# A change to a kernel

A Trainium2 kernel in raw Bass. Each change is traced through the code before it is run; then its result is given, and at the end why.

## The inputs

From the reference program:

~~~python
D_MODEL = 1024
BATCH = 1
SEQ = 256
DEPTH = 2
MEM_LEN = 256
CONV_CH = D_MODEL // 4
CONV_WIDTH = 31
CONV_PAD = (CONV_WIDTH - 1) // 2
DIFF_HEADS = 4
DIFF_W = D_MODEL // 2
DIFF_DV = DIFF_W // DIFF_HEADS
DIFF_DH = DIFF_DV // 2
DIFF_QK_W = DIFF_HEADS * 2 * DIFF_DH
MEM_HEADS = 4
MEM_W = D_MODEL // 4
MEM_DH = MEM_W // MEM_HEADS
MIX_W = CONV_CH + DIFF_W + MEM_W
IN_W = 2 * CONV_CH + 2 * DIFF_QK_W + DIFF_W + MEM_W
D_FF = 4 * D_MODEL
N_BUCKETS = 32
MAX_DISTANCE = 128
Q_BLOCK = 128
ALPHA = (2.0 * DEPTH) ** 0.25
BETA = (8.0 * DEPTH) ** -0.25
LN_EPS = 1e-5
DEPTH_2 = 1
CHUNK = 64
EPS = 1e-6
ATTN_HEADS = 16
HEAD_DIM = 64
Q_RANK = 256
KV_RANK = 128
IDX_HEADS = 16
IDX_DIM = 64
TOPK_MAX = 256
NUM_BUCKETS = 32
D_INNER = 2 * D_MODEL
SSD_HEADDIM = 64
SSD_HEADS = D_INNER // SSD_HEADDIM
SSD_GROUPS = 8
D_STATE = 128
CONV_W = 4
CONV_DIM = D_INNER + 2 * SSD_GROUPS * D_STATE
D_FF_2 = -(-8 * D_MODEL // (3 * 256)) * 256
IN_COLS = int(sum(IN_SIZES))
def setup_inputs(seed=0):
    out = dict(first_inputs(seed))
    for name, value in second_inputs(seed + 1).items():
        if name != "x":
            out[name + "_2"] = value
    return out
def setup_inputs(seed=0):
    import zlib
    import numpy as np
    out = dict(_drawn_inputs(seed))
    spreads = {}
    factors = {'conv_b': 7.12,
     'conv_ln_g': 8.0,
     'conv_ln_b': 8.0,
     'lambda_q1': 3.715,
     'lambda_k1': 3.048,
     'lambda_q2': 4.105,
     'lambda_k2': 4.213,
     'diff_norm_g': 8.0,
     'post_norm_mix_2': 3.797,
     'pre_norm_ffn_2': 2.833,
     'post_norm_ffn_2': 4.113,
     'q_norm_2': 5.859,
     'kv_norm_2': 8.0,
     'rel_bias_2': 4.253,
     'kidx_norm_2': 6.589,
     'conv_b_2': 8.0,
     'd_skip_2': 3.568,
     'ssd_norm_2': 4.002}
    for name, (base, spread) in spreads.items():
        noise = np.random.default_rng([zlib.crc32(name.encode()), seed]).standard_normal(out[name].shape)
        drawn = base * np.exp(spread * noise) if base else spread * noise
        out[name] = __import__('jax').numpy.asarray(drawn.astype(out[name].dtype))
    for name, factor in factors.items():
        out[name] = (out[name] * factor).astype(out[name].dtype)
    return out
~~~

## The kernel

This version passes the check below. Parts that the changes do not touch are left out, as marked.

~~~python
from contextlib import ExitStack
import numpy as np
import concourse.bass as bass
from concourse import mybir
ALU = mybir.AluOpType
ACT = mybir.ActivationFunctionType
F32 = mybir.dt.float32
I32 = mybir.dt.int32
X = mybir.AxisListType.X
P = 128
T = 256
TT = T // P
D = 1024
DC = D // P
DEPTH = 2
FF = 4 * D
FC = FF // P
TAPS = 31
PAD = TAPS // 2
ALPHA = (2.0 * DEPTH) ** 0.25
LN_EPS = 1e-5
RMS_EPS = 1e-6
RING = 3
ACCS = 4
# ... lines 25 to 35 stand in the diff
LAYER_ROWS = {"b_in": (0, 18), "conv_b": (18, 2), "conv_ln_g": (20, 2), "conv_ln_b": (22, 2), "b_out": (24, 8),
              "ln1_g": (32, 8), "ln1_b": (40, 8), "ln2_g": (48, 8), "ln2_b": (56, 8), "diff_norm_g": (64, 1),
              "conv_w": (65, 62)}
SHARED_ROWS = {"emb_ln_g": (0, 8), "emb_ln_b": (8, 8), "ada_b_2": (16, 48), "pre_norm_mix_2": (64, 8),
               "post_norm_mix_2": (72, 8), "pre_norm_ffn_2": (80, 8), "post_norm_ffn_2": (88, 8),
               "q_norm_2": (96, 2), "kv_norm_2": (98, 1), "ssd_norm_2": (99, 16), "c_2": (115, 8)}
def layer_units():
# ... lines 43 to 55 stand in the diff
SSD_GROUPS = 8
INNER = 2 * D
FF2 = 2816
FC2 = FF2 // P
TOPK = 64
STEPS2 = 16
# ... lines 62 to 65 left out
COL_Z, COL_XBC, COL_DT, COL_GA, COL_GB = 464, 2512, 6608, 6640, 7664
def block_units():
    def cols(name, first, n, kn=8):
        return [[(name, 0, kn, c, UCOLS, 0)] for c in range(first, first + n, UCOLS)]
    units = [[("w_in_2", 0, 8, 0, COL_Z, 0)], [("w_uq_2", 0, 2, 0, 2048, 0)], [("w_qidx_2", 0, 2, 0, 1024, 0)]]
# ... lines 71 to 80 left out
def arrived(n):
    before = 16 * DEPTH * LAYER_UNITS // RING
    return before + 16 * sum(len(BLOCK_UNITS[m]) for m in range(n % RING, n + 1, RING))
class Steps:
# ... lines 85 to 90 left out
        self.before, self.layer, self.n = self.n, layer, self.n
# ... lines 92 to 99 left out
    def link(self, ins):
        self.mark(ins)
        self.sync()
def build(nc, a, out, stop=None):
    with ExitStack() as ctx:
        def sb(name, shape, dt=F32):
            return ctx.enter_context(nc.sbuf_tensor(name, shape, dt))
        def sem(name):
            return ctx.enter_context(nc.semaphore(name))
        ring = sb("ring", [P, RING, UROWS, UCOLS])
        ident = sb("ident", [P, P])
        sumcol = sb("sumcol", [P, 1])
# ... lines 112 to 119 left out
        ysq = sb("ysq", [P, DC, T])
        st = sb("st", [P, 2, T])
        stw = sb("stw", [P, 2, T])
        hid = sb("hid", [P, FC, T])
        big = sb("big", [P, 32, T])
# ... lines 125 to 127 left out
        mid = sb("mid", [P, 24, T])
# ... lines 129 to 135 left out
        work = sb("work", [P, 14, T])
        lg, pr, at = [work[:, 4 * i:4 * i + 4, :].rearrange("p (a b) t -> p a b t", a=2) for i in range(3)]
        osq = work[:, 12, :]
        pt = sb("pt", [P, 2, 4, P])
# ... lines 140 to 189 left out
        silc = sb("silc", [P, 2, DC])
# ... lines 191 to 195 left out
        lpr = hid[:, 26, :].rearrange("p (i d) -> p i d", i=2)
        le = sb("le", [P, 2, 2, DEPTH])
        oneh = hid[0:32, 28:30, :].rearrange("p a b -> p (a b)")
        tab1 = sb("tab1", [32, 4])
        bn = sb("bn", [P, TT, 2, 6])
        mv = sb("mv", [P, TT, 2])
        rs0 = sb("rs0", [P, TT])
        xtok = hid[:, 0:8, :].rearrange("p a b -> p (a b)").rearrange("p (t d) -> p t d", t=TT)
        mtok = hid[:, 8:16, :].rearrange("p a b -> p (a b)").rearrange("p (t d) -> p t d", t=TT)
        offs = hid[:, 16:24, :].rearrange("p a b -> p (a b)").rearrange("p (h j) -> p h j", h=4)
        strips = nc.dram_tensor("strips", (4 * P * 2 * T + T,), F32).ap()
# ... lines 207 to 213 stand in the diff
        used = sem("used")
        filled = sem("filled")
        drained = sem("drained")
        act_seq, dve_seq = sem("act_seq"), sem("dve_seq")
        silc_exp = sem("silc_exp")
        ada_summed, ada_full, ada_back = sem("ada_summed"), sem("ada_full"), sem("ada_back")
        xnorm, xnorm_exp = sem("xnorm"), sem("xnorm_exp")
        le_ready, zeroed = sem("le_ready"), sem("zeroed")
        x_ready = sem("x_ready")
        e_ready, u_ready = sem("e_ready"), sem("u_ready")
        lam_exp, lam_in = sem("lam_exp"), sem("lam_in")
        cur_ready = sem("cur_ready")
        s_full, s_free = sem("s_full"), sem("s_free")
        nm_ready, exp_done, at_ready = sem("nm_ready"), sem("exp_done"), sem("at_ready")
        t_full, pt_ready = sem("t_full"), sem("pt_ready")
        o_full, o_drained = sem("o_full"), sem("o_drained")
        h_ready, xtok_ready = sem("h_ready"), sem("xtok_ready")
        osq_ready, rms_ready, mix_ready = sem("osq_ready"), sem("rms_ready"), sem("mix_ready")
        conv_done, cstat, csub, csq_ready, cnorm, cexp = map(sem, (
            "conv_done", "cstat", "csub", "csq_ready", "cnorm", "cexp"))
# ... lines 234 to 239 stand in the diff
        i_full, i_free, relu_ready, relu_used = map(sem, ("i_full", "i_free", "relu_ready", "relu_used"))
        pre_used, silu_done = sem("pre_used"), sem("silu_done")
        dt_sum, dt_exp, dt_log, da_ready = map(sem, ("dt_sum", "dt_exp", "dt_log", "da_ready"))
        cb_full, cb_free, ab_full, d_ready, dexp_ready, m_ready = map(sem, (
            "cb_full", "cb_free", "ab_full", "d_ready", "dexp_ready", "m_ready"))
        gate_used, ys_ready, zy_ready, zsq_ready, gy_ready, mix2_ready = map(sem, (
            "gate_used", "ys_ready", "zy_ready", "zsq_ready", "gy_ready", "mix2_ready"))
        xres_ready, hf_ready, fin_ready, msq_ready = map(sem, ("xres_ready", "hf_ready", "fin_ready", "msq_ready"))
        units = layer_units()
        block = ctx.enter_context(nc.Block())
# ... lines 250 to 253 left out
        def _(sp):
            sp.sem_inc(used, RING)
# ... lines 256 to 281 left out
            for n, parts in enumerate(BLOCK_UNITS):
# ... lines 283 to 285 left out
                for name, k0, kn, c0, cn, at_col in parts:
                    if name == "w_uv_2":
                        sp.dma_start(flat[:, 0:1024].rearrange("p (h d) -> p h d", d=64),
                                     a[name].rearrange("h c d -> c h d")).then_inc(loaded[s], 16)
                        continue
                    src = a[name][k0 * P:(k0 + kn) * P, c0:c0 + cn].rearrange("(k p) n -> p k n", p=P)
                    dst = ring[:, s, 0:kn, at_col:at_col + cn] if cn <= UCOLS else flat[:, 0:kn * cn].rearrange("p (k n) -> p k n", n=cn)
                    sp.dma_start(dst, src).then_inc(loaded[s], 16)
# ... lines 294 to 298 left out
        def _(pool):
            for dst, name in ((tri, "k_tri"), (lo, "k_lo"), (diff, "k_diff"), (tab2, "rel_bias_2")):
                pool.dma_start(dst[:, :], a[name]).then_inc(consts2_in, 16)
# ... lines 302 to 306 left out
            for g in range(4):
                pool.dma_start(posk[32 * g:32 * g + 32, :], positions[:, 64 * g:64 * g + 64].broadcast_to([32, 64])).then_inc(pos_in, 16)
            pool.dma_start(posq, positions.broadcast_to([P, T])).then_inc(pos_in, 16)
            for t in range(TT):
                pool.dma_start(post[:, t:t + 1], positions[:, t * P:(t + 1) * P].rearrange("o p -> p o")).then_inc(pos_in, 16)
            pool.wait_ge(drained, ACCS + 8)
            pool.dma_start(strips[0:4 * P * 2 * T].rearrange("(h p j) -> p h j", p=P, h=4), offs).then_inc(bias_out, 16)
            pool.wait_ge(bias_out, 16)
            for h in range(4):
                for t in range(TT):
# ... lines 317 to 328 stand in the diff
                else:
                    src = a[name].rearrange("l (r p) -> r l p", p=P)
                act.dma_start(prow[r:r + n, 0:DEPTH, :], src).then_inc(small_in, 16)
            bank = [0]
            def full():
                act.wait_ge(filled, steps.layer * LAYER_ACCS + bank[0] + 1)
                bank[0] += 1
                return acc[(bank[0] - 1) % ACCS]
            act.preload_act_table_set("natural_log_exp_and_others")
            for j in range(4):
                b = full()
                act.activation(memT[:, 2 * j:2 * j + 2, :], b[:, :, :], ACT.Copy).then_inc(drained, 1)
# ... lines 341 to 343 left out
            for h in range(4):
                b = full()
                act.activation(offs[:, h, :], b[:, :, :], ACT.Copy).then_inc(drained, 1)
# ... lines 347 to 350 left out
            act.activation(pcol[:, 0:2, 0:127], b[:, :, 0:127], ACT.Copy).then_inc(drained, 1)
            for i, n in ((2, 123), (3, 128), (4, 33)):
                b = full()
                act.activation(pcol[:, i, 0:n], b[:, 0, 0:n], ACT.Copy).then_inc(drained, 1)
            act.wait_ge(drained, ACCS + 10)
            act.activation(silc[:, 0, :], pcol[:, 2, 115:123], ACT.Exp, scale=-1.0).then_inc(silc_exp, 1)
# ... lines 357 to 369 left out
            def weights_back(i, n):
                act.wait_ge(t_full, l * STEPS + i + 1)
                act.activation(pt[:, i % 2, 0:n, :], ptb[:, 0:n, :], ACT.Copy).then_inc(pt_ready, 1)
            def output_back(i):
                act.wait_ge(o_full, l * STEPS + i + 1)
                h, t = i // 2, i % 2
                dst = mixed[:, 2 + h, t * P:(t + 1) * P]
# ... lines 377 to 380 left out
                ins.then_inc(o_drained, 1)
                if i < DIFF_STEPS and t == 1:
                    act.wait_ge(o_drained, l * STEPS + i + 2)
                    act.activation(osq, mixed[:, 2 + h, :], ACT.Square).then_inc(osq_ready, 1)
            def slot(k):
# ... lines 386 to 389 left out
                if 0 <= k - 2 < STEPS:
                    output_back(k - 2)
            def norm_out(g0, b0, count):
                for c in range(DC):
                    act.wait_ge(yn_ready, count + c // 2 + 1)
                    act.activation(x[:, c, :], y[:, c, :], ACT.Identity, scale=pc[:, g0 + c:g0 + c + 1],
                                   bias=pc[:, b0 + c:b0 + c + 1]).then_inc(x_ready, 1)
            def statistics(which):
                b = full()
                act.activation(st[:, :, :], b[:, :, :], ACT.Copy).then_inc(drained, 1)
                act.wait_ge(var_ready, 2 * l + which + 1)
# ... lines 401 to 407 stand in the diff
                bank[0] = 0
                def full():
                    act.wait_ge(filled, l * LAYER_ACCS + HEAD_ACCS + bank[0] + 1)
                    bank[0] += 1
                    return acc[(bank[0] - 1) % ACCS]
                def biased(dst, src, col):
                    return act.activation(dst, src, ACT.Identity, bias=pc[:, col:col + 1])
                b = full()
                for j, half in enumerate((slice(0, 64), slice(64, 128))):
                    ins = act.activation(kz[half, j, 4:6, :], b[half, :, :], ACT.Copy)
                ins.then_inc(drained, 1)
                b = full()
                act.activation(vm, b[:, :, :], ACT.Copy).then_inc(drained, 1)
# ... lines 421 to 424 left out
                ins.then_inc(drained, 1)
# ... lines 426 to 428 left out
                ins.then_inc(drained, 1)
                for j in range(2):
# ... lines 431 to 433 left out
                    ins.then_inc(drained, 1)
# ... lines 435 to 441 left out
                for k in range(STEPS + 2):
# ... lines 443 to 449 left out
                    elif k in (4, 6, 8, 10):
                        h = (k - 4) // 2
                        b = full()
                        act.activation(rst[:, h % 2, :], b[:, 0, :], ACT.Ln, bias=LN_EPS).then_inc(drained, 1)
                        act.wait_ge(drained, l * LAYER_ACCS + HEAD_ACCS + ACCS + bank[0])
                        act.activation(rst[:, h % 2, :], rst[:, h % 2, :], ACT.Exp, scale=-0.5).then_inc(rms_ready, 1)
                    if k == 5:
                        b = full()
                        act.activation(cst[:, 0, :], b[:, 0, :], ACT.Copy).then_inc(drained, 1)
                    if k == 6:
                        act.wait_ge(csub, l + 1)
                        act.activation(csq, cy, ACT.Square).then_inc(csq_ready, 1)
                    if k == 7:
                        b = full()
                        act.activation(cst[:, 1, :], b[:, 0, :], ACT.Ln, bias=LN_EPS).then_inc(drained, 1)
                        act.wait_ge(drained, l * LAYER_ACCS + HEAD_ACCS + ACCS + bank[0])
# ... lines 466 to 474 left out
                for j in range(4):
                    b = full()
                    for i in range(2):
                        ins = biased(y[:, 2 * j + i, :], b[:, i, :], 24 + 2 * j + i)
                    ins.then_inc(drained, 1)
                for j in range(4):
# ... lines 481 to 497 stand in the diff
                assert bank[0] == LAYER_ACCS
                steps.end_layers()
            l = DEPTH
            bank[0] = 0
            DONE = HEAD_ACCS + ACCS + DEPTH * LAYER_ACCS
            def copied(dst, src, func=ACT.Copy, **more):
                act.activation(dst, src, func, **more).then_inc(drained, 1)
            def own_drain():
                act.wait_ge(drained, DONE + bank[0])
# ... lines 507 to 511 left out
            def modulated(first, gain, shift):
                for c in range(DC):
                    act.wait_ge(yn_ready, first + c // 2 + 1)
                    act.activation(y[:, c, :], y[:, c, :], ACT.Identity, scale=mcol[:, gain, c:c + 1],
                                   bias=mod2[:, shift + c:shift + c + 1]).then_inc(h2_ready, 1)
            act.wait_ge(x_ready, 4 + 16 * DEPTH)
            act.wait_ge(consts2_in, 16 * 8)
            act.activation(expa[:, :], per_head[:, 1, :], ACT.Exp).then_inc(dt_exp, 1)
            for j in range(4):
                act.activation(ysq[:, 2 * j:2 * j + 2, :], x[:, 2 * j:2 * j + 2, :], ACT.Square).then_inc(xsq_ready, 1)
# ... lines 522 to 526 left out
            act.activation(latsq[0], ql, ACT.Square).then_inc(lat_sq, 1)
# ... lines 528 to 541 left out
            for ci in range(8):
                for t in range(TT):
                    b = full()
                    dst = bias2[:, t, :, :].rearrange("p h (g s) -> p s g h", g=4)[:, 8 * ci:8 * ci + 8]
# ... lines 546 to 634 left out
            for j in range(4):
                copied(y[:, 2 * j:2 * j + 2, :], full()[:, :, :])
                own_drain()
                act.activation(hid[:, 2 * j:2 * j + 2, :], y[:, 2 * j:2 * j + 2, :], ACT.Square).then_inc(msq_ready, 1)
            inverse_rms()
            for j in range(4):
                act.wait_ge(xres_ready, 2 * j + 2)
                act.activation(hid[:, 8 + 2 * j:10 + 2 * j, :], x[:, 2 * j:2 * j + 2, :], ACT.Square).then_inc(xsq_ready, 1)
# ... lines 643 to 651 left out
            for j in range(4):
                copied(y[:, 2 * j:2 * j + 2, :], full()[:, :, :])
                own_drain()
                act.activation(ysq[:, 2 * j:2 * j + 2, :], y[:, 2 * j:2 * j + 2, :], ACT.Square).then_inc(msq_ready, 1)
            inverse_rms()
            for t in range(TT):
                for j in range(2):
                    b = full()
                    act.activation(otok[:, t, 512 * j:512 * j + 512], b[:, :, :].rearrange("p a b -> p (a b)"), ACT.Copy)\
                        .then_inc(out_ready, 1)
        @block.vector
        def _(dve):
# ... lines 664 to 669 stand in the diff
            dve.memset(pre[:, :, :, :], 0.0)
            dve.wait_ge(x_in, 16)
            for t in range(TT):
                for j in range(2):
                    steps.mark(dve.bn_stats(bn[:, t, j, :], xtok[:, t, 512 * j:512 * j + 512]))
            steps.sync()
# ... lines 676 to 679 left out
            for t in range(TT):
                ts(xtok[:, t, :], xtok[:, t, :], mv[:, t, 0:1], rs0[:, t:t + 1], ALU.subtract, ALU.mult).then_inc(xtok_ready, 1)
# ... lines 682 to 697 left out
            def logits(i):
                dve.wait_ge(s_full, l * STEPS + i + 1)
# ... lines 700 to 705 left out
                dve.wait_ge(s_free, l * STEPS + i + 3)
                dve.tensor_reduce(nm[:, i % 2, :], lg[:, i % 2, :, :], X, ALU.max, negate=True).then_inc(nm_ready, 1)
            def attention(i, diff=False):
                dve.wait_ge(exp_done, l * STEPS + i + 1)
                s = i % 2
                steps.link(dve.reciprocal(rz[:, s, :], zz[:, s, :]))
                if diff:
                    steps.link(tt(rz[:, s, 1:2], rz[:, s, 1:2], lc[:, 0:1], ALU.mult))
                    steps.link(ts(at[:, s, 0, :], pr[:, s, 0, :], rz[:, s, 0:1], None, ALU.mult))
                    stt(at[:, s, 0, :], pr[:, s, 1, :], rz[:, s, 1:2], at[:, s, 0, :], ALU.mult, ALU.add)\
                        .then_inc(at_ready, 1)
                else:
# ... lines 718 to 723 stand in the diff
                dve.wait_ge(drained, value)
                pair = slice(2 * j, 2 * j + 2)
                stt(y[:, pair, :], x[:, pair, :], ALPHA, y[:, pair, :], ALU.mult, ALU.add).then_inc(y_ready, 1)
            def normalise(which, drained_value):
                dve.wait_ge(drained, drained_value)
                steps.link(tt(stw[:, 0, :], st[:, 0, :], st[:, 0, :], ALU.mult))
                tt(stw[:, 0, :], st[:, 1, :], stw[:, 0, :], ALU.subtract).then_inc(var_ready, 1)
                def centred(j):
                    pair = slice(2 * j, 2 * j + 2)
                    steps.mark(tt(y[:, pair, :], y[:, pair, :], over(st[:, 0, :], 2), ALU.subtract))
                centred(0)
                for j in range(4):
                    if j + 1 < 4:
                        centred(j + 1)
                    if j == 0:
                        dve.wait_ge(rstd_ready, 2 * l + which + 1)
# ... lines 740 to 745 stand in the diff
            steps.mark(dve.tensor_copy(thr[:, :], posk[:, :]))
            steps.sync()
            steps.mark(ts(thr[:, :], thr[:, :], lo[:, 0:1], None, ALU.subtract))
            steps.mark(ts(posq, posq, 6, None, ALU.arith_shift_right))
            steps.mark(ts(post[:, :], post[:, :], 6, None, ALU.arith_shift_right))
            steps.sync()
            steps.link(dve.tensor_copy(postf[:, :], post[:, :]))
            for t in range(TT):
                steps.mark(ts(adm[:, t, :], posq, postf[:, t:t + 1], None, ALU.is_le))
            for i in range(2):
                half = slice(64 * i, 64 * i + 64)
                steps.mark(dve.tensor_copy(dskip[half, :], per_head[half, 2, :].rearrange("p (c i) -> p c i", i=2)[:, :, i]))
            dve.wait_ge(bias_in, 16 * 8)
            with dve.Fori(0, DEPTH) as l:
                steps.begin_layers(l)
                done = l * LAYER_ACCS + HEAD_ACCS + ACCS
                dve.wait_ge(x_ready, 16 * l + 4)
                dve.wait_ge(drained, done - 0)
# ... lines 764 to 769 left out
                ts(lcol[:, 6:7], pc[:, 64:65], lc[:, 2:3], None, ALU.mult).then_inc(cur_ready, 1)
                dve.wait_ge(drained, done + 4)
# ... lines 772 to 785 left out
                for k in range(STEPS + 1):
# ... lines 787 to 790 left out
                    if k in (5, 7, 9, 11):
                        h = (k - 5) // 2
                        dve.wait_ge(rms_ready, 4 * l + h + 1)
                        stt(mixed[:, 2 + h, :], mixed[:, 2 + h, :], lcol[:, 6:7], rst[:, h % 2, :], ALU.mult, ALU.mult)\
                            .then_inc(mix_ready, 1)
                    if k == 5:
                        dve.wait_ge(drained, done + 14)
                        tt(cy, cy, over(cst[:, 0, :], 2), ALU.subtract).then_inc(csub, 1)
                    if k == 8:
                        dve.wait_ge(cstat, l + 1)
                        tt(cy, cy, over(cst[:, 1, :], 2), ALU.mult).then_inc(cnorm, 1)
                    if k == STEPS:
                        dve.wait_ge(cexp, l + 1)
# ... lines 804 to 825 stand in the diff
            def bank_out(n):
                dve.wait_ge(drained, DONE + n)
            def times_rstd(dst, src, count):
                dve.wait_ge(rstd_ready, 2 * DEPTH + count)
                for j in range(4):
                    pair = slice(2 * j, 2 * j + 2)
                    tt(dst[:, pair, :], src[:, pair, :], over(stw[:, 1, :], 2), ALU.mult).then_inc(yn_ready, 1)
            dve.wait_ge(ada_back, DEPTH)
            steps.link(tt(mod2[:, :], mod[:, :, :].rearrange("p l c -> p (l c)"), pcol[:, 2, 16:64], ALU.add))
            steps.mark(stt(mcol[:, 0, :], mod2[:, 8:16], 1.0, pcol[:, 2, 64:72], ALU.add, ALU.mult))
# ... lines 836 to 840 left out
            def bias_steps(ci):
                if ci >= 2:
                    dve.wait_ge(filled, HEAD_ACCS + DEPTH * LAYER_ACCS + 7 + 2 * (ci - 1))
# ... lines 844 to 857 left out
            for i in range(2):
                half = slice(64 * i, 64 * i + 64)
# ... lines 860 to 1027 left out
        def _(pe):
            bank = [0]
            units_done = [0]
            to_release = [0]
            def mm(dst, w, m, start, stop):
                ins = pe.matmul(dst, w, m, start=start, stop=stop, skip_group_check=True)
                if to_release[0] and not stop:
                    to_release[0] -= 1
                    ins.then_inc(used, 1)
                return ins
# ... lines 1038 to 1111 left out
            with pe.Fori(0, DEPTH) as l:
                bank[0] = 0
                units_done[0] = 0
                done = l * LAYER_ACCS + HEAD_ACCS
                def free_bank():
                    pe.wait_ge(drained, done + bank[0] + 1)
                    bank[0] += 1
                    return acc[(bank[0] - 1) % ACCS]
                def ready(n):
                    pe.wait_ge(drained, done + ACCS + n)
                def next_unit():
                    n = units_done[0]
                    pe.wait_ge(loaded[n % RING], 16 * (LAYER_UNITS // RING * l + n // RING + 1))
                    units_done[0] += 1
                    return ring[:, n % RING]
                def features(w, tiles, moving, written=None):
                    for j in range(0, len(tiles), 2):
                        b = free_bank()
                        for i, c in enumerate(tiles[j:j + 2]):
                            for k in range(DC):
                                if written is not None and j == 0 and i == 0:
                                    pe.wait_ge(written[0], written[1] + k + 1)
                                ins = mm(b[:, i, :], w[:, k, c * P:(c + 1) * P], moving[:, k, :], k == 0, k == DC - 1)
                        ins.then_inc(filled, 1)
# ... lines 1136 to 1148 left out
                for k in range(STEPS + 2):
# ... lines 1150 to 1176 left out
                    if k == 5:
# ... lines 1178 to 1181 left out
                        ins.then_inc(filled, 1)
                    if k == 7:
# ... lines 1184 to 1187 left out
                        ins.then_inc(filled, 1)
                    if k >= 11:
                        if k == 11:
                            ws = [next_unit(), next_unit()]
                            bs = [free_bank() for _ in range(4)]
                        for n, c in {11: ((1, 2), (2, 3)), 12: ((3, 4), (4, 5)), 13: ((5, 0), (5, 1), (5, 6), (5, 7))}[k]:
                            pe.wait_ge(mix_ready, 5 * l + n)
                            if c == 6:
                                pe.wait_ge(o_drained, STEPS * (l + 1) + 1)
                            for j in range(DC):
                                ins = mm(bs[j // 2][:, j % 2, :], ws[j // 4][:, c, j % 4 * P:(j % 4 + 1) * P],
                                         mixed[:, c, :], c == 2 and j % 2 == 0, c == 7)
                                if c == 7 and j % 2:
                                    ins.then_inc(filled, 1)
                        if k == 13:
                            to_release[0] += 2
                def statistics(which):
                    b = free_bank()
                    for c in range(DC):
                        pe.wait_ge(sq_ready, 8 * l + 4 * which + c // 2 + 1)
                        mm(b[:, 0, :], ones[:, 0, :], y[:, c, :], c == 0, False)
# ... lines 1209 to 1242 stand in the diff
            l = DEPTH
            bank[0] = 0
            units_done[0] = 0
            done = DEPTH * LAYER_ACCS + HEAD_ACCS
            def next_unit():
                n = units_done[0]
                pe.wait_ge(loaded[n % RING], arrived(n))
                units_done[0] += 1
                return ring[:, n % RING]
            def mean_squares(semaphore, first, per, src, chunks, which=0, col=0, b=None, last=True):
                if b is None:
                    b = free_bank()
                for c in range(chunks):
                    if semaphore is not None:
                        pe.wait_ge(semaphore, first + c // per + 1)
                    ins = mm(b[:, col, :], ones[:, which, :], src[:, c, :], c == 0, c == chunks - 1)
                if last:
                    ins.then_inc(filled, 1)
# ... lines 1261 to 1271 left out
            ins.then_inc(filled, 1)
# ... lines 1273 to 1368 left out
            for j in range(4):
                b = free_bank()
                for h in range(4 * j, 4 * j + 4):
                    half = 64 * (h % 2)
# ... lines 1373 to 1416 left out
            for g in range(SSD_GROUPS):
# ... lines 1418 to 1428 left out
                for q in range(4):
                    h = 4 * g + q
                    half = slice(64 * (q % 2), 64 * (q % 2) + 64)
# ... lines 1432 to 1437 left out
            def long_product(src, chunks, per_unit, semaphore, per):
                bs = [free_bank() for _ in range(2)]
                for k0 in range(0, chunks, per_unit):
                    w = next_unit()
                    for k in range(min(per_unit, chunks - k0)):
                        kk = k0 + k
# ... lines 1444 to 1475 left out
def constants():
    rel = np.arange(-(T - 1), T + 1)
    half, exact = 16, 8
# ... lines 1479 to 1504 left out
    group = np.arange(P)[:, None, None] // 32 == np.arange(4)[None, :, None]
# ... lines 1506 to 1520 left out
~~~

## The check

Each version is built for the chip and then run in the instruction-level simulator with its race detector on. The run must end, and the outputs must be finite and agree with the reference within bounds. A version can fail by a data race, a semaphore race, a deadlock, NaN or inf, wrong values, a read of memory that it has not written, or a refusal by the build. The simulator fills memory that was never written with NaN and refuses most reads of bytes that still belong to an earlier tile.

## Change 1, to the kernel above

~~~diff
--- before.py
+++ after.py
@@ -25,11 +25,14 @@
 UCOLS = 512
 UROWS = 8
 LAYER_UNITS = 30
-ADA_AFTER = range(1, 7)
-ADA_FIRST = 10
-LAYER_ACCS = 44
+ADA_UP, ADA_DOWN = (1, 3, 5), (0, 2, 4)
+LAYER_ACCS = 24
 ACT_STEPS = 4
 DVE_STEPS = 150
+H, Q = T // 2, UCOLS // 2
+UP_UNITS, DOWN_UNITS = FF // UCOLS, 2 * (FF // (UROWS * P))
+FFN_UNITS = UP_UNITS + DOWN_UNITS
+GROUPS = UP_UNITS + 2
 STEPS = 12
 DIFF_STEPS = 8
 HEAD_ACCS = 16
@@ -43,13 +46,23 @@
     units = [("w_mem_kv", 0, 8, 0, 512)]
     units += [("w_in", 0, 8, c, min(UCOLS, 2304 - c)) for c in range(0, 2304, UCOLS)]
     units += [("w_out", 0, 8, c, UCOLS) for c in range(0, D, UCOLS)]
-    for j in range(FF // UCOLS):
+    ada = [("ada_w_2", 0, 8, j * UCOLS, UCOLS) for j in range(6)]
+    for j in range(UP_UNITS):
         units += [("w_up", 0, 8, j * UCOLS, UCOLS)]
-        if j in ADA_AFTER:
-            units += [("ada_w_2", 0, 8, (j - ADA_AFTER[0]) * UCOLS, UCOLS)]
-    units += [("w_down", k, 8, c, UCOLS) for c in range(0, D, UCOLS) for k in range(0, FC, UROWS)]
+        if j in ADA_UP:
+            units += [ada.pop(0)]
+    for j in range(DOWN_UNITS):
+        units += [("w_down", j // 2 * UROWS, 8, j % 2 * UCOLS, UCOLS)]
+        if j in ADA_DOWN:
+            units += [ada.pop(0)]
     assert len(units) == LAYER_UNITS
     return units
+def ffn_positions():
+    names = [u[0] for u in layer_units()]
+    return ([n for n, name in enumerate(names) if name in ("w_up", "w_down")],
+            [n for n, name in enumerate(names) if name == "ada_w_2"])
+FFN_AT, ADA_AT = ffn_positions()
+ADA_POSITIONS = [*ADA_UP, *(UP_UNITS + j for j in ADA_DOWN)]
 TAPS2 = 4
 HEADS2 = 16
 SSD_HEADS = 32
@@ -207,7 +220,15 @@
         acc = [ctx.enter_context(nc.psum_tensor(f"acc{i}", [P, 2, T], F32)) for i in range(ACCS)]
         scr = [ctx.enter_context(nc.psum_tensor(f"scr{i}", [P, 2, T], F32)) for i in range(2)]
         ptb = ctx.enter_context(nc.psum_tensor("ptb", [P, 4, P], F32))
-        pvb = ctx.enter_context(nc.psum_tensor("pvb", [P, 2, P], F32))
+        pvw = ctx.enter_context(nc.psum_tensor("pvw", [P, 4, P], F32))
+        pvb = pvw[:, 0:2, :]
+        pv_z = pvw[:, :, :].rearrange("p (h a) b -> p h (a b)", h=2)
+        tsum = [t.rearrange("p a b -> p (a b)").rearrange("p (i k n) -> p i k n", i=3, k=4) for t in (mid[:, 0:12, :], work[:, 0:12, :])]
+        sx = ysq[:, :, :].rearrange("p a b -> p (a b)").rearrange("p (i k t) -> p i k t", i=4, k=4)
+        sh = big[:, 16:28, :].rearrange("p a b -> p (a b)").rearrange("p (b i k t) -> p b i k t", b=2, i=3, k=4)
+        pair01, pair23 = big[:, 28:30, :], big[:, 30:32, :]
+        spare = pt[:, :, :, :].rearrange("p i a b -> p (i a b)").rearrange("p (s n) -> p s n", n=T)
+        pair45, m13 = spare[:, 0:2, :], spare[:, 2:4, :]
         consts_in, x_in, mem_in, small_in, bias_out, bias_in = map(sem, (
             "consts_in", "x_in", "mem_in", "small_in", "bias_out", "bias_in"))
         loaded = [sem(f"loaded{i}") for i in range(RING)]
@@ -234,6 +255,10 @@
         y_ready, sq_ready, st_ready, var_ready, rstd_ready, yn_ready = map(sem, (
             "y_ready", "sq_ready", "st_ready", "var_ready", "rstd_ready", "yn_ready"))
         out_ready, stored = sem("out_ready"), sem("stored")
+        t_ready, t_free, sx_ready, sh_ready = map(sem, ("t_ready", "t_free", "sx_ready", "sh_ready"))
+        ma_full, mb_full, mc_full, mz_full = map(sem, ("ma_full", "mb_full", "mc_full", "mz_full"))
+        ma_free, mb_free, mc_free, mz_free = map(sem, ("ma_free", "mb_free", "mc_free", "mz_free"))
+        c_step, relu_done = sem("c_step"), sem("relu_done")
         pos_in, consts2_in, adm_ready = sem("pos_in"), sem("consts2_in"), sem("adm_ready")
         xsq_ready, h2_ready, lat_sq, lat_rstd, lat_ready = map(sem, ("xsq_ready", "h2_ready", "lat_sq", "lat_rstd", "lat_ready"))
         blk_ready, step_ready = sem("blk_ready"), sem("step_ready")
@@ -317,12 +342,28 @@
                     first = h * P * 2 * T + T - 1 - t * P
                     src = strips[first:first + P * (2 * T - 1)].rearrange("(p j) -> p j", p=P)[:, 0:T]
                     pool.dma_start(bias1[:, h * TT + t, :], src).then_inc(bias_in, 16)
+            with pool.Fori(0, DEPTH) as l:
+                for q in range(4):
+                    a11, a12 = hid[:, 8 * q:8 * q + 4, 0:H], hid[:, 8 * q + 4:8 * q + 8, 0:H]
+                    a21, a22 = hid[:, 8 * q:8 * q + 4, H:T], hid[:, 8 * q + 4:8 * q + 8, H:T]
+                    s1, s2, s4 = sh[:, q % 2, 0], sh[:, q % 2, 1], sh[:, q % 2, 2]
+                    base = 16 * l + 4 * q
+                    pool.wait_ge(h_ready, UP_UNITS * l + 2 * q + 2)
+                    if q >= 2:
+                        pool.wait_ge(t_free, (DOWN_UNITS - 2) * l + 2 * (q - 2) + 2)
+                    pool.tensor_tensor(s1, a21, a22, ALU.add).then_inc(sh_ready, 1)
+                    pool.wait_ge(sh_ready, base + 1)
+                    pool.tensor_tensor(a21, a11, a21, ALU.subtract).then_inc(sh_ready, 1)
+                    pool.tensor_tensor(s2, s1, a11, ALU.subtract).then_inc(sh_ready, 1)
+                    pool.wait_ge(sh_ready, base + 3)
+                    pool.tensor_tensor(s4, a12, s2, ALU.subtract).then_inc(sh_ready, 1)
         @block.scalar
         def _(act):
             steps = Steps(act, act_seq, ACT_STEPS)
             act.sem_inc(drained, ACCS)
             act.sem_inc(pt_ready, 1)
             act.sem_inc(o_drained, 1)
+            act.sem_inc(ma_free, 2)
             for name, (r, n) in LAYER_ROWS.items():
                 if name == "conv_w":
                     src = a[name].rearrange("l t (c p) -> (t c) l p", p=P)
@@ -401,7 +442,7 @@
                 steps.link(act.activation(stw[:, 0, :], stw[:, 0, :], ACT.Ln, bias=LN_EPS))
                 act.activation(stw[:, 1, :], stw[:, 0, :], ACT.Exp, scale=-0.5).then_inc(rstd_ready, 1)
             def squares(which, j):
-                act.wait_ge(y_ready, 8 * l + 4 * which + j + 1)
+                act.wait_ge(y_ready, 8 * l + 4 * which + (j // 2 * 2 + 2 if which else j + 1))
                 act.activation(ysq[:, 2 * j:2 * j + 2, :], y[:, 2 * j:2 * j + 2, :], ACT.Square).then_inc(sq_ready, 1)
             with act.Fori(0, DEPTH) as l:
                 steps.begin_layers(l)
@@ -481,17 +522,28 @@
                     squares(0, j)
                 statistics(0)
                 norm_out(32, 40, 8 * l)
-                for j in range(FC // 2):
-                    b = full()
-                    act.activation(hid[:, 2 * j:2 * j + 2, :], b[:, :, :], ACT.Relu).then_inc(drained, 1)
-                    act.wait_ge(drained, l * LAYER_ACCS + HEAD_ACCS + ACCS + bank[0])
-                    act.activation(hid[:, 2 * j:2 * j + 2, :], hid[:, 2 * j:2 * j + 2, :], ACT.Square).then_inc(h_ready, 1)
+                def first_bank(g):
+                    act.wait_ge(ma_full, GROUPS * l + g + 1)
+                    act.wait_ge(mz_free, GROUPS * l + g + 1)
+                    act.activation(m13, acc[2 * (1 - g % 2)][:, :, :], ACT.Copy).then_inc(ma_free, 1)
+                def hidden(g):
+                    act.wait_ge(mz_free, GROUPS * l + g + 2)
+                    for half, c in ((slice(0, H), pair01), (slice(H, T), pair45)):
+                        act.activation(hid[:, 4 * g:4 * g + 4, half], c.rearrange("p n (i t) -> p (n i) t", t=H), ACT.Relu)\
+                           .then_inc(relu_done, 1)
+                    act.wait_ge(relu_done, 2 * UP_UNITS * l + 2 * g + 2)
+                    act.activation(hid[:, 4 * g:4 * g + 4, :], hid[:, 4 * g:4 * g + 4, :], ACT.Square).then_inc(h_ready, 1)
+                for g in range(UP_UNITS):
+                    if g >= 1:
+                        hidden(g - 1)
+                    first_bank(g)
+                hidden(UP_UNITS - 1)
+                first_bank(UP_UNITS)
                 act.wait_ge(ada_full, l + 1)
                 act.activation(mod[:, bass.ds(l, 1), :].rearrange("p o c -> p (o c)"),
                                ptb[:, 0, 0:24], ACT.Copy).then_inc(ada_back, 1)
+                first_bank(UP_UNITS + 1)
                 for j in range(4):
-                    b = full()
-                    act.activation(y[:, 2 * j:2 * j + 2, :], b[:, :, :], ACT.Copy).then_inc(drained, 1)
                     squares(1, j)
                 statistics(1)
                 norm_out(48, 56, 8 * l + 4)
@@ -664,6 +716,9 @@
             steps = Steps(dve, dve_seq, DVE_STEPS)
             tt, ts, stt = dve.tensor_tensor, dve.tensor_scalar, dve.scalar_tensor_tensor
             dve.sem_inc(s_free, 2)
+            dve.sem_inc(mb_free, 2)
+            dve.sem_inc(mc_free, 2)
+            dve.sem_inc(mz_free, 1)
             steps.mark(dve.memset(upad[:, :, :], 0.0))
             dve.memset(sumcol[:, :], 1.0)
             dve.memset(kiz[:, :, :], 0.0)
@@ -718,6 +773,16 @@
                     for j in range(2):
                         ins = ts(at[:, s, j, :], pr[:, s, j, :], rz[:, s, j:j + 1], None, ALU.mult)
                     ins.then_inc(at_ready, 1)
+            def ada_sums(j):
+                n = ADA_AT[j]
+                dve.wait_ge(loaded[n % RING], 16 * (LAYER_UNITS // RING * l + n // RING + 1))
+                w = ring[:, n % RING]
+                steps.link(ts(w[:, 0, :], w[:, 0, :], silc[:, 1, 0:1], None, ALU.mult))
+                for k in range(1, DC):
+                    ins = stt(w[:, 0, :], w[:, k, :], silc[:, 1, k:k + 1], w[:, 0, :], ALU.mult, ALU.add)
+                    if k < DC - 1:
+                        steps.link(ins)
+                ins.then_inc(ada_summed, 1)
             def over(ap, n):
                 return ap.unsqueeze(1).broadcast_to([P, n, T])
             def residual(j, value, count):
@@ -740,6 +805,47 @@
                     pair = slice(2 * j, 2 * j + 2)
                     steps.sync(1 if j + 1 < 4 else 0)
                     tt(y[:, pair, :], y[:, pair, :], over(stw[:, 1, :], 2), ALU.mult).then_inc(yn_ready, 1)
+            def weight_sums(u):
+                n = FFN_AT[u]
+                w, t, base = ring[:, n % RING], tsum[u % 2], 4 * (FFN_UNITS * l + u)
+                b11, b12, b21, b22 = w[:, 0:4, 0:Q], w[:, 0:4, Q:], w[:, 4:8, 0:Q], w[:, 4:8, Q:]
+                dve.wait_ge(loaded[n % RING], 16 * (LAYER_UNITS // RING * l + n // RING + 1))
+                if u >= UP_UNITS + 2:
+                    dve.wait_ge(t_free, (DOWN_UNITS - 2) * l + u - UP_UNITS - 1)
+                tt(t[:, 0], b12, b11, ALU.subtract).then_inc(t_ready, 1)
+                tt(b12, b22, b12, ALU.subtract).then_inc(t_ready, 1)
+                dve.wait_ge(t_ready, base + 1)
+                tt(t[:, 1], b22, t[:, 0], ALU.subtract).then_inc(t_ready, 1)
+                dve.wait_ge(t_ready, base + 3)
+                tt(t[:, 2], b21, t[:, 1], ALU.subtract).then_inc(t_ready, 1)
+            def token_sums():
+                dve.wait_ge(x_ready, 16 * l + 4 + DC)
+                a11, a12, a21, a22 = x[:, 0:4, 0:H], x[:, 4:8, 0:H], x[:, 0:4, H:T], x[:, 4:8, H:T]
+                tt(sx[:, 0], a21, a22, ALU.add).then_inc(sx_ready, 1)
+                tt(sx[:, 2], a11, a21, ALU.subtract).then_inc(sx_ready, 1)
+                dve.wait_ge(sx_ready, 4 * l + 1)
+                tt(sx[:, 1], sx[:, 0], a11, ALU.subtract).then_inc(sx_ready, 1)
+                dve.wait_ge(sx_ready, 4 * l + 3)
+                tt(sx[:, 3], a12, sx[:, 1], ALU.subtract).then_inc(sx_ready, 1)
+            def combine(g):
+                s = 1 - g % 2
+                before = GROUPS * l + g
+                z = pv_z[:, 1 if g == GROUPS - 1 else 0, :]
+                if g == GROUPS - 1:
+                    dve.wait_ge(y_ready, 8 * l + 6)
+                if 1 <= g <= UP_UNITS:
+                    dve.wait_ge(relu_done, 2 * UP_UNITS * l + 2 * g)
+                dve.wait_ge(ma_free, before + 3)
+                dve.wait_ge(mb_full, before + 1)
+                tt(pair01, m13[:, 0:1, :].broadcast_to([P, 2, T]), acc[2 * s + 1][:, :, :], ALU.add).then_inc(mb_free, 1)
+                dve.wait_ge(mb_free, before + 3)
+                dve.wait_ge(mc_full, before + 1)
+                tt(pair23, pair01[:, 1:2, :].broadcast_to([P, 2, T]), scr[s][:, :, :], ALU.add).then_inc(c_step, 1)
+                dve.wait_ge(c_step, 2 * GROUPS * l + 2 * g + 1)
+                tt(pair45[:, 1, :], pair23[:, 0, :], scr[s][:, 1, :], ALU.add).then_inc(mc_free, 1)
+                tt(pair01[:, 1, :], pair23[:, 1, :], m13[:, 1, :], ALU.add).then_inc(c_step, 1)
+                dve.wait_ge(mz_full, before + 1)
+                tt(pair45[:, 0, :], pair23[:, 0, :], z, ALU.add).then_inc(mz_free, 1)
             dve.wait_ge(pos_in, 16 * 7)
             dve.wait_ge(consts2_in, 16 * 8)
             steps.mark(dve.tensor_copy(posqf[:, :], posq))
@@ -804,22 +910,28 @@
                         steps.link(ts(ce, ce, 1.0, None, ALU.add))
                         steps.link(dve.reciprocal(ce, ce))
                         tt(mixed[:, 0:2, :], ca, ce, ALU.mult).then_inc(mix_ready, 1)
+                dve.wait_ge(o_drained, STEPS * (l + 1) + 1)
+                weight_sums(0)
                 for j in range(4):
                     residual(j, done + 19 + j, 0)
                 normalise(0, done + 23)
-                for j in range(len(ADA_AFTER)):
-                    n = ADA_FIRST + 2 * j
-                    dve.wait_ge(loaded[n % RING], 16 * (LAYER_UNITS // RING * l + n // RING + 1))
-                    w = ring[:, n % RING]
-                    steps.link(ts(w[:, 0, :], w[:, 0, :], silc[:, 1, 0:1], None, ALU.mult))
-                    for k in range(1, DC):
-                        ins = stt(w[:, 0, :], w[:, k, :], silc[:, 1, k:k + 1], w[:, 0, :], ALU.mult, ALU.add)
-                        if k < DC - 1:
-                            steps.link(ins)
-                    ins.then_inc(ada_summed, 1)
-                for j in range(4):
-                    residual(j, done + 40 + j, 0)
-                normalise(1, done + 44)
+                token_sums()
+                for u in range(FFN_UNITS):
+                    if u in ADA_POSITIONS:
+                        ada_sums(ADA_POSITIONS.index(u))
+                    if u + 1 < FFN_UNITS:
+                        weight_sums(u + 1)
+                    if u < UP_UNITS:
+                        combine(u)
+                    elif u >= FFN_UNITS - 2:
+                        h = u - (FFN_UNITS - 2)
+                        combine(UP_UNITS + h)
+                        quad = slice(4 * h, 4 * h + 4)
+                        dve.wait_ge(mz_free, GROUPS * l + UP_UNITS + h + 2)
+                        for half, c in ((slice(0, H), pair01), (slice(H, T), pair45)):
+                            stt(y[:, quad, half], x[:, quad, half], ALPHA, c.rearrange("p n (i t) -> p (n i) t", t=H),
+                                ALU.mult, ALU.add).then_inc(y_ready, 1)
+                normalise(1, done + 24)
                 steps.end_layers()
             l = DEPTH
             DONE = HEAD_ACCS + ACCS + DEPTH * LAYER_ACCS
@@ -1209,34 +1321,84 @@
                         ins = mm(b[:, 1, :], ones[:, 0, :], ysq[:, c, :], False, c == DC - 1)
                     ins.then_inc(filled, 1)
                 statistics(0)
-                for u in range(FF // UCOLS):
-                    features(next_unit(), [0, 1, 2, 3], x, (x_ready, 16 * l + 4) if u == 0 else None)
+                def seven(u, g, w, a11, a12, a22, s_of, s_sem, s_base, order, first, last):
+                    s, t = 1 - g % 2, tsum[u % 2]
+                    t_base = 4 * (FFN_UNITS * l + u)
+                    group = GROUPS * l + g
+                    z = pv_z[:, 1 if g == GROUPS - 1 else 0, :]
+                    z_first = first and g != GROUPS - 1
+                    for m in order:
+                        if m == "m1":
+                            if first:
+                                pe.wait_ge(ma_free, group + 1)
+                            product(w[:, 0:4, 0:Q], a11, acc[2 * s][:, 0, :], first, last, 4 if u == 0 else None)
+                        elif m == "m2":
+                            if first:
+                                pe.wait_ge(mb_free, group + 1)
+                            product(w[:, 4:8, 0:Q], a12, acc[2 * s + 1][:, 0, :], first, last, 8 if u == 0 else None)
+                        elif m == "m3":
+                            pe.wait_ge(s_sem, s_base + 4)
+                            ins = product(w[:, 4:8, Q:], s_of[3], acc[2 * s][:, 1, :], False, last)
+                            if last:
+                                ins.then_inc(ma_full, 1)
+                        elif m == "m6":
+                            pe.wait_ge(t_ready, t_base + 3)
+                            pe.wait_ge(s_sem, s_base + 3)
+                            ins = product(t[:, 1], s_of[1], acc[2 * s + 1][:, 1, :], False, last)
+                            if last:
+                                ins.then_inc(mb_full, 1)
+                        elif m == "m5":
+                            pe.wait_ge(t_ready, t_base + 1)
+                            pe.wait_ge(s_sem, s_base + 1)
+                            if first:
+                                pe.wait_ge(mc_free, group + 1)
+                            product(t[:, 0], s_of[0], scr[s][:, 1, :], first, last)
+                        elif m == "m7":
+                            pe.wait_ge(t_ready, t_base + 2)
+                            pe.wait_ge(s_sem, s_base + 2)
+                            ins = product(w[:, 0:4, Q:], s_of[2], scr[s][:, 0, :], False, last)
+                            if last:
+                                ins.then_inc(mc_full, 1)
+                        else:
+                            pe.wait_ge(t_ready, t_base + 4)
+                            if z_first or (last and g == GROUPS - 1):
+                                pe.wait_ge(mz_free, group + 1)
+                            ins = product(t[:, 2], a22, z, z_first, last)
+                            ins.then_inc(mz_full if last else t_free, 1)
+                def product(w4, a4, dst, first, last, x_from=None):
+                    for i in range(2):
+                        for k in range(4):
+                            if x_from is not None and i == 0:
+                                pe.wait_ge(x_ready, 16 * l + x_from + k + 1)
+                            ins = mm(dst[:, i * P:(i + 1) * P], w4[:, k, i * P:(i + 1) * P], a4[:, k, :],
+                                     first and i == 0 and k == 0, last and k == 3)
+                    return ins
+                def ada_column(j):
+                    assert units_done[0] == ADA_AT[j]
+                    w = next_unit()
+                    pe.wait_ge(ada_summed, len(ADA_AT) * l + j + 1)
+                    for c in range(4):
+                        ins = pe.matmul(ptb[:, 0, 4 * j + c:4 * j + c + 1], w[:, 0, c * P:(c + 1) * P], sumcol[:, :],
+                                        start=True, stop=True)
+                    if j == len(ADA_AT) - 1:
+                        ins.then_inc(ada_full, 1)
                     to_release[0] += 1
-                    if u in ADA_AFTER:
-                        j = u - ADA_AFTER[0]
-                        assert units_done[0] == ADA_FIRST + 2 * j
-                        w = next_unit()
-                        pe.wait_ge(ada_summed, len(ADA_AFTER) * l + j + 1)
-                        for c in range(4):
-                            ins = pe.matmul(ptb[:, 0, 4 * j + c:4 * j + c + 1], w[:, 0, c * P:(c + 1) * P], sumcol[:, :],
-                                            start=True, stop=True)
-                        if j == len(ADA_AFTER) - 1:
-                            ins.then_inc(ada_full, 1)
-                        to_release[0] += 1
-                for half in range(2):
-                    bs = [free_bank() for _ in range(2)]
-                    for u in range(4):
-                        w = next_unit()
-                        for k in range(DC):
-                            kk = DC * u + k
-                            if half == 0 and k % 2 == 0:
-                                pe.wait_ge(h_ready, FC // 2 * l + kk // 2 + 1)
-                            for j in range(4):
-                                ins = mm(bs[j // 2][:, j % 2, :], w[:, k, j * P:(j + 1) * P], hid[:, kk, :],
-                                         kk == 0 and j % 2 == 0, kk == FC - 1)
-                                if kk == FC - 1 and j % 2:
-                                    ins.then_inc(filled, 1)
-                        to_release[0] += 1
+                usual, opening = ("m1", "m3", "m2", "m6", "m5", "m7", "m4"), ("m1", "m2", "m4", "m5", "m7", "m6", "m3")
+                for u in range(FFN_UNITS):
+                    assert units_done[0] == FFN_AT[u]
+                    w = next_unit()
+                    if u < UP_UNITS:
+                        seven(u, u, w, x[:, 0:4, 0:H], x[:, 4:8, 0:H], x[:, 4:8, H:T], [sx[:, i] for i in range(4)],
+                              sx_ready, 4 * l, usual if u else opening, True, True)
+                    else:
+                        q, h = (u - UP_UNITS) // 2, (u - UP_UNITS) % 2
+                        c = 8 * q
+                        seven(u, UP_UNITS + h, w, hid[:, c:c + 4, 0:H], hid[:, c + 4:c + 8, 0:H], hid[:, c + 4:c + 8, H:T],
+                              [sh[:, q % 2, 0], sh[:, q % 2, 1], hid[:, c:c + 4, H:T], sh[:, q % 2, 2]],
+                              sh_ready, 16 * l + 4 * q, usual, q == 0, q == 3)
+                    to_release[0] += 1
+                    if u in ADA_POSITIONS:
+                        ada_column(ADA_POSITIONS.index(u))
                 statistics(1)
                 assert to_release[0] == 0
                 assert bank[0] == LAYER_ACCS and units_done[0] == LAYER_UNITS
~~~

### Trace

1. Hunks in order.
 - Constants: LAYER_ACCS 44 to 24, UP_UNITS 8, DOWN_UNITS 8, FFN_UNITS 16, GROUPS 10.
 - layer_units: new order of w_up, ada and w_down; FFN_AT, ADA_AT, ADA_POSITIONS.
 - PSUM: pvb becomes the first half of pvw; pv_z splits that bank into two columns. SBUF views: tsum (mid, work), sx (ysq), sh and pair01/pair23 (big 16..31), pair45/m13 (pt).
 - Fourteen semaphores.
 - Pool: a layer loop that writes sh and, in place, the a21 quarter of hid.
 - ACT: ma_free += 2, squares waits, first_bank, hidden.
 - DVE: initial increments, ada_sums, weight_sums, token_sums, combine, the new layer tail.
 - PE: seven, product, ada_column.

2. Units: 1 + 5 + 2 + 8 + 3 + 8 + 3 = 30, equal to LAYER_UNITS. FFN_AT starts 8, 9, 11, 12; ADA_AT starts 10, 13. ADA_POSITIONS = 1, 3, 5, 8, 10, 12 fits `units += [ada.pop(0)]` after j. Down unit u has k0 = 8q and columns 512h, as `q, h = (u - UP_UNITS) // 2, (u - UP_UNITS) % 2` assumes.

3. Is the algebra right? t0 = b12-b11, b12 becomes b22-b12, t1 = b22-t0, t2 = b21-t1. s0 = a21+a22, s1 = s0-a11, s2 = a11-a21, s3 = a12-s1. pair01[0] = M1+M2; pair01[1] = M1+M6 first. pair23 = (M1+M6+M7, M1+M6+M5). pair45[1] adds M5, pair01[1] adds M3, pair45[0] adds z = a22·t2. This is the Winograd form with the fourth sum negated and z added instead of subtracted. The view "p n (i t) -> p (n i) t" gives chunk 2n+i. The arithmetic holds, on hid too, where a21 itself becomes s2.

4. Accumulate bits. m1 starts acc[2s] and m3 then lands on column 1 with start False. The Trainium skill's PSUM page says a first matmul clears the bits of the whole 2 KiB bank over the written quadrants, so m3 and the i = 1 half overwrite. Both orders put m1 before m3, m2 before m6, m5 before m7. Group 9's z never starts; u=8's m4 (z_first) cleared pvw, so u=9 overwrites column 1 and later units add. The up groups start afresh each time. Values are sound.

5. PSUM handover. Group 0 uses acc[2], acc[3], scr[1]. ma_free begins at 2, so nothing there waits for old drains. Bank index 22 (statistics 0) is acc[2]; ACT copied it before x_ready 16l+5, which m1 awaits. Indices 19, 20, 21 drained before normalise (done+23). Group g needs ma_free g+1, i.e. first_bank(g-2); mb and mc likewise need combine(g-2), and z needs mz_free g+1, combine(g-1). Group 8: mz_free 9 = 1+8, combine(7).

6. Does DVE's read of z0 in combine(8) meet PE writing z1 in the same bank at u=15? `if z_first or (last and g == GROUPS - 1): pe.wait_ge(mz_free, group + 1)` asks for 10l+10 = 1 + nine combines. That closes it. Total banks: 4+2+1+1 = 8, exactly full as far as printed.

7. After the FFN: statistics(1) is index 23, acc[3], whose free_bank count is already met. Its first matmul waits sq_ready, from squares(1,0) after y_ready 8l+6, after combine(8) read acc[3]. Next layer's index 0 is acc[0], read by first_bank(9), which precedes squares on ACT; acc[1] was read before y_ready 8l+8. PE has waited all squares. Ordered. 24 is a multiple of 4, so the rotation keeps its phase.

8. Ring. At DVE u=1: ada unit 10 needs unit 7 released; weight_sums(2), unit 11, needs unit 8 released by the first mm of seven(1), whose waits need only earlier work. At u=2: units 9 and 10 leave to_release 2 and the first two mm of seven(2) pay it. No cycle. A slot cannot be refilled under DVE, since m4 waits `t_base + 4` before release.

9. tsum reuse: weight_sums(u+1) follows combine(u-1) while u-1 is an up unit. u=10 waits t_free 6l+1, u=8's m4, its last tsum read. u=15 waits 6l+6, u=13. Six increments per layer match DOWN_UNITS-2. The pool at q=2 waits t_free 2 and q=3 waits 4, freeing sh[0] and sh[1].

10. m1 of the down units has no wait on h_ready. Is hid written? u=8 waits ma_free 10l+9, so first_bank(6) has ended; hidden(5) stands before it on ACT, which the Trainium skill gives as strict FIFO. Chunks 0..23 are done. u=9 waits 10l+10, first_bank(7), after hidden(6): chunks 24..27 for q=3. Chunks 28..31 are read by m2 after m3's wait for sh_ready base+4, and Pool had h_ready 8l+8. Every read is covered.

11. Combine and ACT. combine(g) waits ma_free g+3, its own first_bank. first_bank(g) waits mz_free g+1, combine(g-1), so m13 is free. hidden(g) waits mz_free g+2; combine(g+1) waits relu_done 2g+2. combine(9) waits y_ready 8l+6, both stt of h=0. mb_free before+3 and c_step 20l+2g+1 are own completions. first_bank(8) precedes ada_full (u=12) and first_bank(9); no deadlock.

12. Same-engine pairs. `tt(t[:, 0], b12, b11...)` then `tt(b12, b22, b12...)` is a write after a read, without a wait. The vector page warns about read after write; it says the next op does not start until the pipe empties, when the reads are over. True read-after-writes here all wait. Pool waits base+1 before a21 is overwritten, and base+3 before s4, as the GPSIMD page demands.

13. Aliases. sx is written after x_ready 16l+12, past statistics(0)'s reads, and squares(1) comes after all seven of the up units. pt was read by PE before o_drained STEPS*(l+1)+1, awaited by DVE, and ACT's m13 follows its own output_back. work likewise. Whether mid 0..11 or big 16..31 hold zeros or tables kept across layers stands in left-out lines, and is not guessed. No SBUF tensor grows.

14. Counts: normalise(1, done + 24), y_ready 4+4 per layer, squares(1,j) at 6, 6, 8, 8 with quad 0 for j=0,1. ada_sums makes the same number of linked steps as the removed loop. Pool operands are all SBUF.

15. Nothing printed fails. The riskiest new access is the z1 write beside the z0 read in pvw, closed by the mz_free wait at group 9; next is the unwaited m1 read of hid, closed through ma_free. The remaining doubt is the hidden layout of mid and big. The forecast is a pass.

Verdict before the run: it passes the check (chance of passing: 80 in 100).

### Result

The version passed the check. It also gave the right result on a Trainium2 chip.

## Why change 1 passed

A near version failed with a data race:

~~~text
RaceCondition: Single-core race (core 0)
WRITE(big) without proper synchronization with prior op READ(big) which is DVE instruction #356, but this WRITE is only synchronized with DVE instructions through #355.
Prior Instruction I-2933 : DVE TensorScalarPtr wait:S[mz_free]>=R[DVE_tmp_2684] out=[dt.float32@y_set:[[2048, 128], [256, 4], [1, 128]]] in=[dt.float32@x_set:[[2048, 128], [256, 4], [1, 128]], 1.4142135623730951, dt.float32@big_set+7168:[[8192, 128], [1, 512]]] op0=AluOpType.mult reverse0=False op1=AluOpType.add reverse1=False apply_transpose=False is_tensor_scalar_addr=False is_scalar_tensor_tensor=True is_tensor_tensor_scan=False negate_second_output=False  update:S[y_ready]++1
[cut]
~~~

From that version to this one:

~~~diff
--- before.py
+++ after.py
@@ -832,4 +832,6 @@
                 before = GROUPS * l + g
                 z = pv_z[:, 1 if g == GROUPS - 1 else 0, :]
+                if g == GROUPS - 1:
+                    dve.wait_ge(y_ready, 8 * l + 6)
                 if 1 <= g <= UP_UNITS:
                     dve.wait_ge(relu_done, 2 * UP_UNITS * l + 2 * g)
~~~

The place that broke in the near version is `pair01`, the scratch that `combine` refills while the previous result may still be in use. In the last down units, `combine(8)` fills it, two `stt` instructions read `pair01` and `pair45` into `y`, and `combine(9)` then overwrites `pair01` from the same engine.

The other waits ahead of that write (`ma_free`, `mb_full`) do not cover those reads. Only `if g == GROUPS - 1: dve.wait_ge(y_ready, 8 * l + 6)` does. `y_ready` gains 8 a layer: 4 from `residual`, 2 from the first pair of `stt`, 2 from the second. So 8l+6 means both readers of quad 0 have completed.

The near version lacks exactly those two lines. Its message names a write to `big` against I-2933, an `stt` that waits on `mz_free`, reads `big_set+7168` (28 × 256, the start of `pair01`) and raises `y_ready`. The write was ordered only through DVE #355, one short of reader #356. The printed part of the message does not show the writer; the first write to `pair01` after that `stt`, and the one that the two lines guard, is the first `tt` of `combine(9)`.

The deciding rule comes from the message: the checker did not accept DVE queue order alone for this write after a read. For the up groups `relu_done` does the same job against ACT's reads.

The trace in hindsight. The forecast was right. Step 11 decided it: it names the 8l+6 wait and what it covers, "both stt of h=0". Step 15 ranked other accesses as riskiest.

Step 12 is false in "the next op does not start until the pipe empties": the Trainium skill's vector page adds that a next op that is not held starts earlier, and the message shows a same-engine write after a read being refused. That reasoning would have passed the near version; why the `b12` pair is accepted, nothing printed shows. Step 12 also overstates in "as the GPSIMD page demands": that page asks for a wait where a Pool instruction reads partitions that a different core wrote, and these operands all span the same 128 partitions, so each core reads its own.

The other numbers recount correctly. Step 13 left `mid` and `big` open on left-out lines; the pass settles that for the simulator, and the chip run gave the right result.

To carry over. When one engine reuses a scratch buffer across groups, check that each overwrite waits on a completion of the last reader, including a reader on that same engine, and not only on the producers of the new data.
